# A change to a kernel

A Trainium2 kernel in Tile. Each change is traced through the code before it is run; then its result is given, and at the end why.

## The inputs

From the reference program:

~~~python
D_MODEL = 1024
BATCH = 1
SEQ = 1024
DEPTH = 2
N_MIXERS = 2
HG_HEADS = 8
HG_DK = D_MODEL // HG_HEADS
HG_DV = D_MODEL // HG_HEADS
HG_KDIM = HG_HEADS * HG_DK
HG_VDIM = HG_HEADS * HG_DV
HG_CHUNK = 64
N_HGRN = (DEPTH + 1) // 2
LRU_WIDTH = D_MODEL
LRU_BLOCKS = 4
LRU_BW = LRU_WIDTH // LRU_BLOCKS
CONV_WIDTH = 4
LRU_C = 8.0
N_LRU = DEPTH // 2
D_FF = ((8 * D_MODEL // 3 + 255) // 256) * 256
EPS = 1e-6
kernel_name = "hgrn2_rglru_interleaved_trunk"
_drawn_inputs = setup_inputs
def setup_inputs(seed: int = 0) -> dict:
    key = jax.random.key(seed)
    ks = jax.random.split(key, 24)
    f32 = jnp.float32
    D = D_MODEL
    def nrm(k, shape, fan_in):
        return jax.random.normal(k, shape, f32) * (fan_in ** -0.5)
    x = jax.random.normal(ks[0], (BATCH, SEQ, D), f32)
    norm_mix = 1.0 + 0.02 * jax.random.normal(ks[1], (DEPTH, D), f32)
    norm_ffn = 1.0 + 0.02 * jax.random.normal(ks[2], (DEPTH, D), f32)
    norm_final = 1.0 + 0.02 * jax.random.normal(ks[3], (D,), f32)
    hgrn_w_in = nrm(ks[4], (N_HGRN, D, 2 * HG_KDIM + 2 * HG_VDIM), D)
    hgrn_lb = 0.1 * jax.random.normal(ks[5], (N_HGRN + 1, HG_KDIM), f32)
    hgrn_norm = 1.0 + 0.02 * jax.random.normal(ks[6], (N_HGRN, HG_DV), f32)
    hgrn_w_out = nrm(ks[7], (N_HGRN, HG_VDIM, D), HG_VDIM)
    lru_w_in = nrm(ks[8], (N_LRU, D, 2 * LRU_WIDTH), D)
    lru_conv_w = nrm(ks[9], (N_LRU, CONV_WIDTH, LRU_WIDTH), CONV_WIDTH)
    lru_conv_b = 0.01 * jax.random.normal(ks[10], (N_LRU, LRU_WIDTH), f32)
    lru_wa = nrm(ks[11], (N_LRU, LRU_BLOCKS, LRU_BW, LRU_BW), LRU_BW)
    lru_ba = 0.01 * jax.random.normal(ks[12], (N_LRU, LRU_WIDTH), f32)
    lru_wx = nrm(ks[13], (N_LRU, LRU_BLOCKS, LRU_BW, LRU_BW), LRU_BW)
    lru_bx = 0.01 * jax.random.normal(ks[14], (N_LRU, LRU_WIDTH), f32)
    a0 = jax.random.uniform(ks[15], (N_LRU, LRU_WIDTH), f32, 0.9, 0.999)
    s = a0 ** (1.0 / LRU_C)
    lru_lambda = jnp.log(s) - jnp.log1p(-s)
    lru_w_out = nrm(ks[16], (N_LRU, LRU_WIDTH, D), LRU_WIDTH)
    ffn_w_in = nrm(ks[17], (DEPTH, D, 2 * D_FF), D)
    ffn_w_out = nrm(ks[18], (DEPTH, D_FF, D), D_FF)
    return {"x": x, "norm_mix": norm_mix, "norm_ffn": norm_ffn, "norm_final": norm_final,
            "hgrn_w_in": hgrn_w_in, "hgrn_lb": hgrn_lb, "hgrn_norm": hgrn_norm, "hgrn_w_out": hgrn_w_out,
            "lru_w_in": lru_w_in, "lru_conv_w": lru_conv_w, "lru_conv_b": lru_conv_b,
            "lru_wa": lru_wa, "lru_ba": lru_ba, "lru_wx": lru_wx, "lru_bx": lru_bx,
            "lru_lambda": lru_lambda, "lru_w_out": lru_w_out,
            "ffn_w_in": ffn_w_in, "ffn_w_out": ffn_w_out}
def setup_inputs(seed=0):
    import zlib
    import numpy as np
    out = dict(_drawn_inputs(seed))
    spreads = {}
    factors = {'norm_ffn': 2.933,
     'norm_final': 27.164,
     'hgrn_lb': 6.736,
     'hgrn_norm': 4.136,
     'lru_ba': 200.0,
     'lru_bx': 64.0,
     'lru_conv_b': 8.0,
     'lru_wa': 3.044}
    for name, (base, spread) in spreads.items():
        noise = np.random.default_rng([zlib.crc32(name.encode()), seed]).standard_normal(out[name].shape)
        drawn = base * np.exp(spread * noise) if base else spread * noise
        out[name] = __import__('jax').numpy.asarray(drawn.astype(out[name].dtype))
    for name, factor in factors.items():
        out[name] = (out[name] * factor).astype(out[name].dtype)
    return out
~~~

## The kernel

This version passes the check below.

~~~python
from contextlib import ExitStack
import concourse.bass as bass
import concourse.tile as tile
from concourse import mybir
from concourse.masks import make_identity
from concourse._compat import with_exitstack
F32 = mybir.dt.float32
F32R = mybir.dt.float32r
I32 = mybir.dt.int32
U8 = mybir.dt.uint8
AF = mybir.ActivationFunctionType
ALU = mybir.AluOpType
P = 128
H = 512
EPS = 1e-6
GELU_C = 0.7978845608028654
@with_exitstack
def tile_trunk(
    ctx: ExitStack,
    tc: tile.TileContext,
    x: bass.AP,
    norm_mix: bass.AP,
    norm_ffn: bass.AP,
    norm_final: bass.AP,
    hgrn_w_in: bass.AP,
    hgrn_lb: bass.AP,
    hgrn_norm: bass.AP,
    hgrn_w_out: bass.AP,
    lru_w_in: bass.AP,
    lru_conv_w: bass.AP,
    lru_conv_b: bass.AP,
    lru_wa: bass.AP,
    lru_ba: bass.AP,
    lru_wx: bass.AP,
    lru_bx: bass.AP,
    lru_lambda: bass.AP,
    lru_w_out: bass.AP,
    ffn_w_in: bass.AP,
    ffn_w_out: bass.AP,
    out: bass.AP,
    stop: int = 99,
):
    nc = tc.nc
    _, S, D = x.shape
    KT = D // P
    NHALF = S // H
    CPH = H // P
    DFF = ffn_w_out.shape[1]
    NH = hgrn_w_in.shape[2] // (4 * P)
    NB = lru_wa.shape[1]
    cp = ctx.enter_context(tc.tile_pool(name="const", bufs=1))
    sp = ctx.enter_context(tc.tile_pool(name="work", bufs=2))
    ps = ctx.enter_context(tc.tile_pool(name="psum", bufs=2, space=bass.MemoryType.PSUM))
    BUFS = {"C": 4, "F": 1, "hh": 4, "hl": 4, "raw": 3, "whi": 3, "wlo": 3}
    tt = nc.vector.tensor_tensor
    ts = nc.vector.tensor_scalar
    stt = nc.vector.scalar_tensor_tensor
    act = nc.scalar.activation
    mm = nc.tensor.matmul
    def t2k(tag, name, dtype=F32):
        return sp.tile([P, H], dtype, tag=tag, name=name, bufs=BUFS.get(tag, 2))
    def psb(tag, name):
        return ps.tile([P, H], F32, tag=tag, name=name, bufs={"mm": 4, "lv": 2, "sm": 2}[tag])
    ident = cp.tile([P, P], F32, name="ident")
    make_identity(nc, ident[:])
    ones = cp.tile([P, P], F32, name="ones")
    nc.vector.memset(ones[:], 1.0)
    identi = cp.tile([P, P], U8, name="identi")
    nc.vector.tensor_copy(identi[:], ident[:])
    masks = {}
    for m in (1, 2, 4, 8, 16, 32):
        mf = sp.tile([P, P], F32, tag="dg", name=f"mf{m}")
        nc.gpsimd.memset(mf[:], 0.0)
        v = mf[:].rearrange("p (b h m) -> p b h m", h=2, m=m)[:, :, 1, :]
        nc.gpsimd.memset(v, 1.0)
        nb = P // (2 * m)
        nc.gpsimd.affine_select(
            out=v, in_=v, pattern=[[-2 * m, nb], [0, m]], compare_op=ALU.is_ge, fill=0.0, base=0, channel_multiplier=1
        )
        nc.gpsimd.affine_select(
            out=v, in_=v, pattern=[[2 * m, nb], [0, m]], compare_op=ALU.is_ge, fill=0.0, base=m - 1, channel_multiplier=-1
        )
        mi = cp.tile([P, P], U8, name=f"mask{m}")
        nc.gpsimd.tensor_copy(mi[:], mf[:])
        masks[m] = mi
    xT = [cp.tile([P, S], F32, name=f"xT{d}") for d in range(KT)]
    for t in range(S // P):
        xr = sp.tile([P, D], F32, tag="raw", name=f"xr{t}", bufs=3)
        nc.sync.dma_start(xr[:], x[0, t * P : (t + 1) * P, :])
        for g in range(KT // 4):
            pt = psb("mm", f"ptx{t}_{g}")
            for i in range(4):
                d = 4 * g + i
                nc.tensor.transpose(pt[:, i * P : (i + 1) * P], xr[:, d * P : (d + 1) * P], ident[:])
            for i in range(4):
                d = 4 * g + i
                (nc.vector.tensor_copy if i % 2 else nc.scalar.copy)(
                    xT[d][:, t * P : (t + 1) * P], pt[:, i * P : (i + 1) * P]
                )
    vecs = [
        ("mix", norm_mix.rearrange("l (k p) -> (l k) p", p=P)),
        ("ffn", norm_ffn.rearrange("l (k p) -> (l k) p", p=P)),
        ("fin", norm_final.rearrange("(k p) -> k p", p=P)),
        ("lb", hgrn_lb.rearrange("l (k p) -> (l k) p", p=P)),
        ("hn", hgrn_norm.rearrange("l (k p) -> (l k) p", p=P)),
        ("cw", lru_conv_w.rearrange("j l (k p) -> (j l k) p", p=P)),
        ("cb", lru_conv_b.rearrange("l (k p) -> (l k) p", p=P)),
        ("ba", lru_ba.rearrange("l (k p) -> (l k) p", p=P)),
        ("bx", lru_bx.rearrange("l (k p) -> (l k) p", p=P)),
        ("lam", lru_lambda.rearrange("l (k p) -> (l k) p", p=P)),
    ]
    rows = cp.tile([P, P], F32, name="rows")
    nrows = sum(v.shape[0] for _, v in vecs)
    col = {}
    r0 = 0
    for name, v in vecs:
        nc.scalar.dma_start(rows[r0 : r0 + v.shape[0], :], v)
        col[name] = r0
        r0 += v.shape[0]
    prm_ps = psb("sm", "prm_ps")
    nc.tensor.transpose(prm_ps[:, :nrows], rows[:nrows, :], ident[:nrows, :nrows])
    prm = cp.tile([P, P], F32, name="prm")
    nc.vector.tensor_copy(prm[:, :nrows], prm_ps[:, :nrows])
    def pc(name, i):
        return prm[:, col[name] + i : col[name] + i + 1]
    def pcs(name, i, n):
        return prm[:, col[name] + i : col[name] + i + n]
    def small(name, n=KT):
        return cp.tile([P, n], F32, name=name)
    lbm, lb0, lb1, omlb = small("lbm"), small("lb0"), small("lb1"), small("omlb")
    tt(lbm[:], pcs("lb", 0, KT), pcs("lb", KT, KT), ALU.max)
    tt(lb0[:], pcs("lb", 0, KT), lbm[:], ALU.subtract)
    tt(lb1[:], pcs("lb", KT, KT), lbm[:], ALU.subtract)
    act(lb0[:], lb0[:], AF.Exp)
    act(lb1[:], lb1[:], AF.Exp)
    tt(lb0[:], lb0[:], lb1[:], ALU.add)
    nc.vector.reciprocal(lb0[:], lb0[:])
    tt(omlb[:], lb1[:], lb0[:], ALU.mult)
    sw, sden, ssq, sser = small("sw"), small("sden"), small("ssq"), small("sser")
    nhz, ncz = small("nhz"), small("ncz")
    lam = pcs("lam", 0, KT)
    act(sw[:], lam, AF.Abs)
    act(sw[:], sw[:], AF.Exp, scale=-1.0)
    ts(sden[:], sw[:], 2.0, None, ALU.add)
    nc.vector.reciprocal(sden[:], sden[:])
    tt(sw[:], sw[:], sden[:], ALU.mult)
    tt(ssq[:], sw[:], sw[:], ALU.mult)
    ts(sser[:], ssq[:], 1.0 / 17, 1.0 / 15, ALU.mult, ALU.add)
    for n in (13, 11, 9, 7, 5, 3, 1):
        tt(sser[:], sser[:], ssq[:], ALU.mult)
        ts(sser[:], sser[:], 1.0 / n, None, ALU.add)
    tt(sser[:], sser[:], sw[:], ALU.mult)
    ts(sw[:], lam, -1.0, 0.0, ALU.mult, ALU.max)
    stt(sw[:], sser[:], 2.0, sw[:], ALU.mult, ALU.add)
    ts(nhz[:], sw[:], 4.0, None, ALU.mult)
    ts(ncz[:], sw[:], -8.0, None, ALU.mult)
    def split_w(name, src, shape):
        raw = sp.tile(shape, F32, tag="raw", name=f"raw_{name}", bufs=3)
        nc.sync.dma_start(raw[:], src)
        hi = sp.tile(shape, F32R, tag="whi", name=f"whi_{name}", bufs=3)
        lo = sp.tile(shape, F32R, tag="wlo", name=f"wlo_{name}", bufs=3)
        act(hi[:], raw[:], AF.Copy)
        tt(lo[:], raw[:], hi[:], ALU.subtract)
        return hi, lo
    def w_cols(name, w, c0):
        return split_w(name, w[:, c0 : c0 + P].rearrange("(k p) f -> p k f", p=P), [P, KT, P])
    def w_row(name, w, r):
        return split_w(name, w[r : r + P, :], [P, D])
    def gemm(pt, ops):
        n = len(ops)
        for i, ((wh, wl), (xh, xl)) in enumerate(ops):
            mm(pt, wh, xh, start=(i == 0), stop=False)
            mm(pt, wh, xl, start=False, stop=False)
            mm(pt, wl, xh, start=False, stop=(i == n - 1))
    def rsqrt(name, src, scale, n):
        m = sp.tile([P, n], F32, tag="rs_m", name=f"rm_{name}")
        ts(m[:], src, scale, EPS, ALU.mult, ALU.add)
        yi = sp.tile([P, n], I32, tag="rs_i", name=f"ri_{name}")
        ts(yi[:], m[:].bitcast(I32), -0.5, 1597463007.0, ALU.mult, ALU.add)
        y = yi[:].bitcast(F32)
        for it in range(3):
            a = sp.tile([P, n], F32, tag="rs_a", name=f"ra_{name}_{it}")
            yn = sp.tile([P, n], F32, tag="rs_y", name=f"ry_{name}_{it}")
            tt(a[:], y, y, ALU.mult)
            stt(a[:], a[:], -0.5, m[:], ALU.mult, ALU.mult)
            stt(yn[:], a[:], 1.5, y, ALU.add, ALU.mult)
            y = yn[:]
        return y
    def norm_stats(name, half):
        cs = slice(half * H, (half + 1) * H)
        acc = t2k("F", f"acc_{name}")
        act(acc[:], xT[0][:, cs], AF.Square)
        for d in range(1, KT):
            sq = t2k("A", f"sq_{name}_{d}")
            act(sq[:], xT[d][:, cs], AF.Square)
            tt(acc[:], acc[:], sq[:], ALU.add)
        st = psb("sm", f"st_{name}")
        for i in range(CPH):
            mm(st[:, i : i + 1], acc[:, i * P : (i + 1) * P], ones[:, 0:1], start=True, stop=True)
        return rsqrt(name, st[:, :CPH], 1.0 / D, CPH)
    hcur = {}
    def norm_half(name, wname, wi, half):
        if half == 0:
            hcur["h"] = [sp.tile([P, S], F32R, tag="hnh", name=f"hnh_{name}_{d}", bufs=KT) for d in range(KT)]
            hcur["l"] = [sp.tile([P, S], F32R, tag="hnl", name=f"hnl_{name}_{d}", bufs=KT) for d in range(KT)]
        cs = slice(half * H, (half + 1) * H)
        rs = norm_stats(f"{name}{half}", half)
        bc = psb("sm", f"bc_{name}{half}")
        for i in range(CPH):
            dg = sp.tile([P, P], F32, tag="dg", name=f"dg_{name}{half}_{i}")
            ts(dg[:], ident[:], rs[:, i : i + 1], None, ALU.mult)
            mm(bc[:, i * P : (i + 1) * P], ones[:], dg[:], start=True, stop=True)
        for d in range(KT):
            hn = t2k("B", f"hn_{name}{half}_{d}")
            stt(hn[:], xT[d][:, cs], pc(wname, wi * KT + d), bc[:], ALU.mult, ALU.mult)
            hi, lo = hcur["h"][d][:, cs], hcur["l"][d][:, cs]
            act(hi, hn[:], AF.Copy)
            tt(lo, hn[:], hi, ALU.subtract)
    def hn_ops(ws, half):
        cs = slice(half * H, (half + 1) * H)
        wh, wl = ws
        return [((wh[:, k, :], wl[:, k, :]), (hcur["h"][k][:, cs], hcur["l"][k][:, cs])) for k in range(KT)]
    def out_proj(name, ws, hs, last, after_half=None):
        order = [(d, hf) for hf in range(NHALF) for d in range(KT)] if last else [
            (d, hf) for d in range(KT) for hf in range(NHALF)
        ]
        for d, hf in order:
            po = psb("lv" if not last else "mm", f"po_{name}_{d}_{hf}")
            ds = slice(d * P, (d + 1) * P)
            gemm(po[:], [((w[0][:, ds], w[1][:, ds]), (h[hf][0][:], h[hf][1][:])) for w, h in zip(ws, hs)])
            xs = xT[d][:, hf * H : (hf + 1) * H]
            tt(xs, xs, po[:], ALU.add)
            if last and d == KT - 1 and after_half is not None:
                after_half(hf)
    def split_h(name, src):
        hi = t2k("hh", f"hh_{name}", F32R)
        lo = t2k("hl", f"hl_{name}", F32R)
        act(hi[:], src, AF.Copy)
        tt(lo[:], src, hi[:], ALU.subtract)
        return hi, lo
    def hgrn(after_half):
        w_in, w_out = hgrn_w_in[0], hgrn_w_out[0]
        KD = NH * P
        ats = [cp.tile([P, CPH, P], F32, name=f"at{i}") for i in range(2)]
        for a in ats:
            nc.gpsimd.memset(a[:], 0.0)
        n_at = [0]
        def core(h, half, hd, qt, ft, kt, gt, vt, S0):
            nm = f"{h}_{half}"
            ct = lambda a, c: a[:, c * P : (c + 1) * P]
            at = ats[n_at[0] % 2]
            n_at[0] += 1
            atf = at[:].rearrange("p c t -> p (c t)")
            lv = psb("lv", f"lv0_{nm}")
            for c in range(CPH):
                mm(ct(lv, c), ct(kt, c), ct(qt, c), start=True, stop=True)
            nc.vector.copy_predicated(
                at[:], identi[:].unsqueeze(1).to_broadcast([P, CPH, P]), lv[:].rearrange("p (c t) -> p c t", t=P)
            )
            qp = t2k("D", f"qp_{nm}")
            tt(qp[:], qt[:], ft[:], ALU.mult)
            Tt = t2k("F", f"T_{nm}")
            T, off, m = ft[:], 0, 1
            while m < P:
                lv = psb("lv", f"lv{m}_{nm}")
                if m < 64:
                    for c in range(CPH):
                        mm(ct(lv, c), ct(kt, c), ct(qp, c), start=True, stop=True)
                    nb = P // (2 * m)
                    sel = lambda a: a.rearrange("p c (b h m) -> p c b h m", h=2, m=m)[:, :, :, 1, :]
                    mk = masks[m][:].rearrange("p (b h m) -> p b h m", h=2, m=m)[:, :, 1, :]
                    if m == 1:
                        sq = lambda a: a.rearrange("p c b m -> p c (b m)")
                        mk = mk.rearrange("p b m -> p (b m)").unsqueeze(1).to_broadcast([P, CPH, 64])
                        nc.vector.copy_predicated(
                            at[:].rearrange("p c (b h) -> p c b h", h=2)[:, :, :, 1],
                            mk,
                            lv[:].rearrange("p (c b h) -> p c b h", h=2, c=CPH)[:, :, :, 1],
                        )
                    else:
                        for c in range(CPH):
                            nc.vector.copy_predicated(
                                sel(at[:])[:, c], mk, sel(lv[:].rearrange("p (c t) -> p c t", t=P))[:, c]
                            )
                else:
                    for c in range(CPH):
                        mm(
                            lv[0:64, c * 64 : (c + 1) * 64],
                            kt[:, c * P : c * P + 64],
                            qp[:, c * P + 64 : (c + 1) * P],
                            start=True,
                            stop=True,
                        )
                    nc.vector.tensor_copy(at[0:64, :, 64:P], lv[0:64, : CPH * 64].rearrange("p (c t) -> p c t", t=64))
                n2 = H // (2 * m)
                Tv = T.rearrange("p (n h) -> p n h", h=2)
                qv = qp[:].rearrange("p (n h m) -> p n h m", h=2, m=m)[:, :, 1, :]
                kv = kt[:].rearrange("p (n h m) -> p n h m", h=2, m=m)[:, :, 0, :]
                tt(qv, qv, Tv[:, :, 0:1].to_broadcast([P, n2, m]), ALU.mult)
                tt(kv, kv, Tv[:, :, 1:2].to_broadcast([P, n2, m]), ALU.mult)
                Tn = Tt[:, off : off + n2]
                off += n2
                tt(Tn, Tv[:, :, 0], Tv[:, :, 1], ALU.mult)
                T, m = Tn, 2 * m
            pk = psb("sm", f"pk_{nm}")
            for c in range(CPH):
                nc.tensor.transpose(ct(pk, c), ct(kt, c), ident[:])
            kT = t2k("H", f"kT_{nm}")
            act(kT[:], pk[:], AF.Copy)
            pu = psb("sm", f"pu_{nm}")
            po = psb("mm", f"po_{nm}")
            vs = lambda c: vt[:, c, hd * P : (hd + 1) * P]
            for c in range(CPH):
                mm(ct(pu, c), ct(kT, c), vs(c), start=True, stop=True)
            for c in range(CPH):
                first = half == 0 and c == 0
                mm(ct(po, c), at[:, c, :], vs(c), start=True, stop=first)
                if not first:
                    mm(ct(po, c), ct(qp, c), S0[:], start=False, stop=True)
                if half == NHALF - 1 and c == CPH - 1:
                    continue
                S1 = sp.tile([P, P], F32, tag="S", name=f"S_{nm}_{c}", bufs=3)
                if first:
                    nc.vector.tensor_copy(S1[:], ct(pu, c))
                else:
                    stt(S1[:], S0[:], T[:, c : c + 1], ct(pu, c), ALU.mult, ALU.add)
                S0 = S1
            sq = t2k("A", f"osq_{nm}")
            act(sq[:], po[:], AF.Square)
            ss = sp.tile([P, CPH], F32, tag="ss", name=f"ss_{nm}")
            nc.vector.tensor_reduce(
                ss[:], sq[:].rearrange("p (c v) -> p c v", v=P), mybir.AxisListType.X, ALU.add
            )
            rs = rsqrt(f"o{nm}", ss[:], 1.0 / P, CPH)
            on = t2k("I", f"on_{nm}")
            for c in range(CPH):
                ts(ct(on, c), ct(po, c), rs[:, c : c + 1], None, ALU.mult)
            pt = psb("sm", f"pt_{nm}")
            for c in range(CPH):
                nc.tensor.transpose(ct(pt, c), ct(on, c), ident[:])
            og = t2k("B", f"og_{nm}")
            stt(og[:], pt[:], pc("hn", 0), gt[:], ALU.mult, ALU.mult)
            return split_h(f"o{nm}", og[:]), S0
        def silu_from(tag, name, pt):
            sg = t2k("A", f"sg_{name}")
            act(sg[:], pt[:], AF.Sigmoid)
            o = t2k(tag, f"sl_{name}")
            tt(o[:], sg[:], pt[:], ALU.mult)
            return o
        for hp in range(NH // 2):
            c0 = 2 * KD + hp * 2 * P
            wv = []
            for kk in range(2):
                src = w_in[kk * H : (kk + 1) * H, c0 : c0 + 2 * P].rearrange("(k p) f -> p k f", p=P)
                wv.append(split_w(f"v{hp}_{kk}", src, [P, KT // 2, 2 * P]))
            vts = []
            for half in range(NHALF):
                vt = sp.tile([P, CPH, 2 * P], F32, tag="vt", name=f"vt_{hp}_{half}")
                for c2 in range(CPH // 2):
                    pv = psb("mm", f"pv_{hp}_{half}_{c2}")
                    for cc in range(2):
                        t0 = half * H + (2 * c2 + cc) * P
                        gemm(
                            pv[:, cc * 2 * P : (cc + 1) * 2 * P],
                            [
                                (
                                    (hcur["h"][k][:, t0 : t0 + P], hcur["l"][k][:, t0 : t0 + P]),
                                    (wv[k // 4][0][:, k % 4, :], wv[k // 4][1][:, k % 4, :]),
                                )
                                for k in range(KT)
                            ],
                        )
                    act(vt[:, 2 * c2 : 2 * c2 + 2, :], pv[:].rearrange("p (c f) -> p c f", c=2), AF.Copy)
                vts.append(vt)
            hs = []
            for hd in range(2):
                h = 2 * hp + hd
                wf = w_cols(f"f{h}", w_in, KD + h * P)
                wq = w_cols(f"q{h}", w_in, h * P)
                wg = w_cols(f"g{h}", w_in, 3 * KD + h * P)
                S0 = None
                hh = []
                for half in range(NHALF):
                    nm = f"{h}_{half}"
                    pf = psb("mm", f"pf_{nm}")
                    gemm(pf[:], hn_ops(wf, half))
                    kt = t2k("C", f"k_{nm}")
                    ft = t2k("E", f"f_{nm}")
                    act(kt[:], pf[:], AF.Sigmoid, scale=-1.0)
                    ts(kt[:], kt[:], omlb[:, h : h + 1], None, ALU.mult)
                    ts(ft[:], kt[:], -1.0, 1.0, ALU.mult, ALU.add)
                    pq = psb("mm", f"pq_{nm}")
                    gemm(pq[:], hn_ops(wq, half))
                    qt = silu_from("B", f"q{nm}", pq)
                    pg = psb("mm", f"pg_{nm}")
                    gemm(pg[:], hn_ops(wg, half))
                    gt = silu_from("G", f"g{nm}", pg)
                    o, S0 = core(h, half, hd, qt, ft, kt, gt, vts[half], S0)
                    hh.append(o)
                hs.append(hh)
            ws = [w_row(f"ho{hp}_{i}", w_out, (2 * hp + i) * P) for i in range(2)]
            last = hp == NH // 2 - 1
            out_proj(f"h{hp}", ws, hs, last, after_half)
    def lru(after_half):
        w_in, w_out = lru_w_in[0], lru_w_out[0]
        W = lru_wa.shape[1] * lru_wa.shape[2]
        TB = lru_wa.shape[2] // P
        for n in range(NB):
            ucs, uch = [], []
            for i in range(TB):
                c = n * TB + i
                wu = w_cols(f"u{c}", w_in, W + c * P)
                uc_halves, ucs_halves = [], []
                prev = None
                for half in range(NHALF):
                    nm = f"{c}_{half}"
                    pu = psb("mm", f"pu_{nm}")
                    gemm(pu[:], hn_ops(wu, half))
                    up = sp.tile([P, H + 3], F32, tag="vt", name=f"up_{nm}")
                    if prev is None:
                        nc.vector.memset(up[:, 0:3], 0.0)
                    else:
                        nc.vector.tensor_copy(up[:, 0:3], prev[:, H : H + 3])
                    act(up[:, 3 : H + 3], pu[:], AF.Copy)
                    prev = up
                    uc = t2k("C", f"uc_{nm}")
                    ts(uc[:], up[:, 0:H], pc("cw", c), pc("cb", c), ALU.mult, ALU.add)
                    for tap in range(1, 4):
                        stt(uc[:], up[:, tap : tap + H], pc("cw", tap * KT + c), uc[:], ALU.mult, ALU.add)
                    uc_halves.append(uc)
                    ucs_halves.append(split_h(f"uc{nm}", uc[:]))
                ucs.append(uc_halves)
                uch.append(ucs_halves)
            hs = []
            wab = []
            for gname, w in (("a", lru_wa[0]), ("x", lru_wx[0])):
                wab.append(
                    split_w(f"{gname}{n}", w[n].rearrange("(k p) f -> p k f", p=P), [P, TB, TB * P])
                )
            for i in range(TB):
                c = n * TB + i
                wy = w_cols(f"y{c}", w_in, c * P)
                state = None
                hh = []
                for half in range(NHALF):
                    nm = f"{c}_{half}"
                    gates = []
                    for gi, bname in enumerate(("ba", "bx")):
                        pg = psb("lv", f"pg{gi}_{nm}")
                        wh, wl = wab[gi]
                        sl = slice(i * P, (i + 1) * P)
                        gemm(
                            pg[:],
                            [((wh[:, k, sl], wl[:, k, sl]), (uch[k][half][0][:], uch[k][half][1][:])) for k in range(TB)],
                        )
                        g = t2k("A" if gi else "E", f"gt{gi}_{nm}")
                        act(g[:], pg[:], AF.Sigmoid, bias=pc(bname, c))
                        gates.append(g)
                    r, ig = gates
                    py = psb("mm", f"py_{nm}")
                    gemm(py[:], hn_ops(wy, half))
                    y2 = t2k("G", f"y2_{nm}")
                    act(y2[:], py[:], AF.Square)
                    ts(y2[:], y2[:], 0.044715, 1.0, ALU.mult, ALU.add)
                    tt(y2[:], y2[:], py[:], ALU.mult)
                    act(y2[:], y2[:], AF.Tanh, scale=GELU_C)
                    stt(y2[:], y2[:], 1.0, py[:], ALU.add, ALU.mult)
                    th = t2k("D", f"th_{nm}")
                    act(th[:], r[:], AF.Tanh, scale=nhz[:, c : c + 1])
                    act(r[:], r[:], AF.Exp, scale=ncz[:, c : c + 1])
                    stt(th[:], r[:], 1.0, th[:], ALU.add, ALU.mult)
                    a = t2k("F", f"a_{nm}")
                    ts(a[:], th[:], -1.0, 1.0, ALU.mult, ALU.add)
                    stt(th[:], a[:], 1.0, th[:], ALU.add, ALU.mult)
                    act(th[:], th[:], AF.Sqrt)
                    tt(ig[:], ig[:], ucs[i][half][:], ALU.mult)
                    tt(th[:], th[:], ig[:], ALU.mult)
                    hsn = t2k("H", f"hs_{nm}")
                    nc.vector.tensor_tensor_scan(
                        hsn[:], a[:], th[:], 0.0 if state is None else state[:, H - 1 : H], ALU.mult, ALU.add
                    )
                    state = hsn
                    my = t2k("I", f"my_{nm}")
                    stt(my[:], hsn[:], 0.5, y2[:], ALU.mult, ALU.mult)
                    hh.append(split_h(f"my{nm}", my[:]))
                hs.append(hh)
            ws = [w_row(f"lo{n}_{i}", w_out, (n * TB + i) * P) for i in range(TB)]
            out_proj(f"l{n}", ws, hs, n == NB - 1, after_half)
    def ffn(l, after_half):
        w_in, w_out = ffn_w_in[l], ffn_w_out[l]
        G = 2
        NG = DFF // (G * P)
        for g in range(NG):
            hs = []
            for i in range(G):
                f = g * G + i
                wg = w_cols(f"fg{l}_{f}", w_in, f * P)
                wu = w_cols(f"fu{l}_{f}", w_in, DFF + f * P)
                hh = []
                for half in range(NHALF):
                    nm = f"{l}_{f}_{half}"
                    pg = psb("mm", f"pfg_{nm}")
                    gemm(pg[:], hn_ops(wg, half))
                    pu = psb("mm", f"pfu_{nm}")
                    gemm(pu[:], hn_ops(wu, half))
                    sl = t2k("A", f"fsl_{nm}")
                    act(sl[:], pg[:], AF.Silu)
                    hv = t2k("B", f"fh_{nm}")
                    tt(hv[:], sl[:], pu[:], ALU.mult)
                    hh.append(split_h(f"f{nm}", hv[:]))
                hs.append(hh)
            ws = [w_row(f"fo{l}_{g}_{i}", w_out, (g * G + i) * P) for i in range(G)]
            out_proj(f"f{l}_{g}", ws, hs, g == NG - 1, after_half)
    def final_half(half):
        cs = slice(half * H, (half + 1) * H)
        rs = norm_stats(f"fin{half}", half)
        xw = []
        for d in range(KT):
            ts(xT[d][:, cs], xT[d][:, cs], pc("fin", d), None, ALU.mult)
        for i in range(CPH):
            t0 = half * H + i * P
            ot = sp.tile([P, D], F32, tag="raw", name=f"ot{half}_{i}", bufs=3)
            for g in range(KT // 4):
                pt = psb("mm", f"ptf{half}_{i}_{g}")
                for j in range(4):
                    nc.tensor.transpose(pt[:, j * P : (j + 1) * P], xT[4 * g + j][:, t0 : t0 + P], ident[:])
                if g % 2:
                    ts(ot[:, g * H : (g + 1) * H], pt[:], rs[:, i : i + 1], None, ALU.mult)
                else:
                    act(ot[:, g * H : (g + 1) * H], pt[:], AF.Copy, scale=rs[:, i : i + 1])
            nc.sync.dma_start(out[0, t0 : t0 + P, :], ot[:])
    def dump():
        for d in range(KT):
            nc.sync.dma_start(out[0, d * P : (d + 1) * P, :], xT[d][:])
    for half in range(NHALF):
        norm_half("n0", "mix", 0, half)
    phases = [
        (hgrn, lambda hf: norm_half("n1", "ffn", 0, hf)),
        (lambda ah: ffn(0, ah), lambda hf: norm_half("n2", "mix", 1, hf)),
        (lru, lambda hf: norm_half("n3", "ffn", 1, hf)),
        (lambda ah: ffn(1, ah), final_half),
    ]
    for i, (ph, ah) in enumerate(phases):
        if i == stop:
            dump()
            return
        ph(ah if i + 1 != stop else None)
_INS = [
    "x", "norm_mix", "norm_ffn", "norm_final", "hgrn_w_in", "hgrn_lb", "hgrn_norm", "hgrn_w_out",
    "lru_w_in", "lru_conv_w", "lru_conv_b", "lru_wa", "lru_ba", "lru_wx", "lru_bx", "lru_lambda",
    "lru_w_out", "ffn_w_in", "ffn_w_out",
]
_OUTS = [((1, 1024, 1024), "float32")]
def kernel(**inputs):
    import numpy as _np
    import concourse.bacc as _bacc
    import concourse.tile as _tile
    from concourse import mybir as _mybir
    from concourse.bass_utils import run_bass_kernel_spmd as _run
    nc = _bacc.Bacc("TRN2", target_bir_lowering=False, num_devices=1)
    arrays, args = {}, []
    for name in _INS:
        a = _np.ascontiguousarray(inputs[name])
        arrays[f"in_{name}_dram"] = a
        args.append(nc.dram_tensor(f"in_{name}_dram", a.shape, _mybir.dt.from_np(a.dtype), kind="ExternalInput").ap())
    for i, (shape, dtype) in enumerate(_OUTS):
        dt = _mybir.dt.from_np(_np.dtype(dtype))
        args.append(nc.dram_tensor(f"out_{i}_dram", shape, dt, kind="ExternalOutput").ap())
    with _tile.TileContext(nc) as tc:
        tile_trunk(tc, *args)
    r = _run(nc, [arrays], core_ids=[0])
    return r.results[0]["out_0_dram"]
~~~

## The check

Each version is built for the chip and then run in the instruction-level simulator with its race detector on. The run must end, and the outputs must be finite and agree with the reference within bounds. A version can fail by a data race, a semaphore race, a deadlock, NaN or inf, wrong values, a read of memory that it has not written, or a refusal by the build. The simulator fills memory that was never written with NaN and refuses most reads of bytes that still belong to an earlier tile. Tile gives a tile its slot at its first write; tiles of one tag take their slots in the order in which the code first writes them, while other ready work may be reordered; a deadlock over slots is found when the kernel is built.

## Change 1, to the kernel above

~~~diff
--- before.py
+++ after.py
@@ -14,6 +14,7 @@
 H = 512
 EPS = 1e-6
 GELU_C = 0.7978845608028654
+G_LV, G_PK, G_PU, G_PO, LAG = 1300.0, 1000.0, 1500.0, 5500.0, 1000.0
 @with_exitstack
 def tile_trunk(
     ctx: ExitStack,
@@ -65,8 +66,8 @@
     make_identity(nc, ident[:])
     ones = cp.tile([P, P], F32, name="ones")
     nc.vector.memset(ones[:], 1.0)
-    identi = cp.tile([P, P], U8, name="identi")
-    nc.vector.tensor_copy(identi[:], ident[:])
+    identi = cp.tile([P, CPH, P], U8, name="identi")
+    nc.vector.tensor_copy(identi[:], ident[:].unsqueeze(1).to_broadcast([P, CPH, P]))
     masks = {}
     for m in (1, 2, 4, 8, 16, 32):
         mf = sp.tile([P, P], F32, tag="dg", name=f"mf{m}")
@@ -80,8 +81,8 @@
         nc.gpsimd.affine_select(
             out=v, in_=v, pattern=[[2 * m, nb], [0, m]], compare_op=ALU.is_ge, fill=0.0, base=m - 1, channel_multiplier=-1
         )
-        mi = cp.tile([P, P], U8, name=f"mask{m}")
-        nc.gpsimd.tensor_copy(mi[:], mf[:])
+        mi = cp.tile([P, CPH, P], U8, name=f"mask{m}")
+        nc.vector.tensor_copy(mi[:], mf[:].unsqueeze(1).to_broadcast([P, CPH, P]))
         masks[m] = mi
     xT = [cp.tile([P, S], F32, name=f"xT{d}") for d in range(KT)]
     for t in range(S // P):
@@ -109,7 +110,7 @@
         ("bx", lru_bx.rearrange("l (k p) -> (l k) p", p=P)),
         ("lam", lru_lambda.rearrange("l (k p) -> (l k) p", p=P)),
     ]
-    rows = cp.tile([P, P], F32, name="rows")
+    rows = sp.tile([P, P], F32, tag="dg", name="rows")
     nrows = sum(v.shape[0] for _, v in vecs)
     col = {}
     r0 = 0
@@ -166,12 +167,21 @@
         return split_w(name, w[:, c0 : c0 + P].rearrange("(k p) f -> p k f", p=P), [P, KT, P])
     def w_row(name, w, r):
         return split_w(name, w[r : r + P, :], [P, D])
+    def pe(ins):
+        return tc.keep_in_program_order(ins)
     def gemm(pt, ops):
         n = len(ops)
         for i, ((wh, wl), (xh, xl)) in enumerate(ops):
             mm(pt, wh, xh, start=(i == 0), stop=False)
             mm(pt, wh, xl, start=False, stop=False)
             mm(pt, wl, xh, start=False, stop=(i == n - 1))
+    def gemm_gen(pt, ops):
+        n = len(ops)
+        for i, ((wh, wl), (xh, xl)) in enumerate(ops):
+            pe(mm(pt, wh, xh, start=(i == 0), stop=False))
+            pe(mm(pt, wh, xl, start=False, stop=False))
+            pe(mm(pt, wl, xh, start=False, stop=(i == n - 1)))
+            yield
     def rsqrt(name, src, scale, n):
         m = sp.tile([P, n], F32, tag="rs_m", name=f"rm_{name}")
         ts(m[:], src, scale, EPS, ALU.mult, ALU.add)
@@ -245,86 +255,84 @@
         for a in ats:
             nc.gpsimd.memset(a[:], 0.0)
         n_at = [0]
-        def core(h, half, hd, qt, ft, kt, gt, vt, S0):
+        state = {}
+        def core(h, half, hd, qt, ft, kt, gt, vt, sink, flags):
             nm = f"{h}_{half}"
             ct = lambda a, c: a[:, c * P : (c + 1) * P]
             at = ats[n_at[0] % 2]
             n_at[0] += 1
-            atf = at[:].rearrange("p c t -> p (c t)")
             lv = psb("lv", f"lv0_{nm}")
             for c in range(CPH):
-                mm(ct(lv, c), ct(kt, c), ct(qt, c), start=True, stop=True)
-            nc.vector.copy_predicated(
-                at[:], identi[:].unsqueeze(1).to_broadcast([P, CPH, P]), lv[:].rearrange("p (c t) -> p c t", t=P)
-            )
+                pe(mm(ct(lv, c), ct(kt, c), ct(qt, c), start=True, stop=True))
+            nc.vector.copy_predicated(at[:], identi[:], lv[:].rearrange("p (c t) -> p c t", t=P))
             qp = t2k("D", f"qp_{nm}")
             tt(qp[:], qt[:], ft[:], ALU.mult)
+            yield G_LV
             Tt = t2k("F", f"T_{nm}")
             T, off, m = ft[:], 0, 1
             while m < P:
                 lv = psb("lv", f"lv{m}_{nm}")
                 if m < 64:
                     for c in range(CPH):
-                        mm(ct(lv, c), ct(kt, c), ct(qp, c), start=True, stop=True)
-                    nb = P // (2 * m)
-                    sel = lambda a: a.rearrange("p c (b h m) -> p c b h m", h=2, m=m)[:, :, :, 1, :]
-                    mk = masks[m][:].rearrange("p (b h m) -> p b h m", h=2, m=m)[:, :, 1, :]
+                        pe(mm(ct(lv, c), ct(kt, c), ct(qp, c), start=True, stop=True))
                     if m == 1:
-                        sq = lambda a: a.rearrange("p c b m -> p c (b m)")
-                        mk = mk.rearrange("p b m -> p (b m)").unsqueeze(1).to_broadcast([P, CPH, 64])
-                        nc.vector.copy_predicated(
-                            at[:].rearrange("p c (b h) -> p c b h", h=2)[:, :, :, 1],
-                            mk,
-                            lv[:].rearrange("p (c b h) -> p c b h", h=2, c=CPH)[:, :, :, 1],
-                        )
+                        sel = lambda a: a.rearrange("p (b h) -> p b h", h=2)[:, :, 1]
                     else:
-                        for c in range(CPH):
-                            nc.vector.copy_predicated(
-                                sel(at[:])[:, c], mk, sel(lv[:].rearrange("p (c t) -> p c t", t=P))[:, c]
-                            )
+                        sel = lambda a: a.rearrange("p (b h m) -> p b h m", h=2, m=m)[:, :, 1, :]
+                    flat = lambda a: a[:].rearrange("p c t -> p (c t)")
                 else:
                     for c in range(CPH):
-                        mm(
-                            lv[0:64, c * 64 : (c + 1) * 64],
-                            kt[:, c * P : c * P + 64],
-                            qp[:, c * P + 64 : (c + 1) * P],
-                            start=True,
-                            stop=True,
+                        pe(
+                            mm(
+                                lv[0:64, c * 64 : (c + 1) * 64],
+                                kt[:, c * P : c * P + 64],
+                                qp[:, c * P + 64 : (c + 1) * P],
+                                start=True,
+                                stop=True,
+                            )
                         )
-                    nc.vector.tensor_copy(at[0:64, :, 64:P], lv[0:64, : CPH * 64].rearrange("p (c t) -> p c t", t=64))
                 n2 = H // (2 * m)
                 Tv = T.rearrange("p (n h) -> p n h", h=2)
                 qv = qp[:].rearrange("p (n h m) -> p n h m", h=2, m=m)[:, :, 1, :]
                 kv = kt[:].rearrange("p (n h m) -> p n h m", h=2, m=m)[:, :, 0, :]
+                tt(kv, kv, Tv[:, :, 1:2].to_broadcast([P, n2, m]), ALU.mult)
                 tt(qv, qv, Tv[:, :, 0:1].to_broadcast([P, n2, m]), ALU.mult)
-                tt(kv, kv, Tv[:, :, 1:2].to_broadcast([P, n2, m]), ALU.mult)
                 Tn = Tt[:, off : off + n2]
                 off += n2
                 tt(Tn, Tv[:, :, 0], Tv[:, :, 1], ALU.mult)
+                if m < 64:
+                    nc.vector.copy_predicated(sel(flat(at)), sel(flat(masks[m])), sel(lv[:]))
+                else:
+                    nc.scalar.copy(at[0:64, :, 64:P], lv[0:64, : CPH * 64].rearrange("p (c t) -> p c t", t=64))
                 T, m = Tn, 2 * m
+                yield G_LV
             pk = psb("sm", f"pk_{nm}")
             for c in range(CPH):
-                nc.tensor.transpose(ct(pk, c), ct(kt, c), ident[:])
+                pe(nc.tensor.transpose(ct(pk, c), ct(kt, c), ident[:]))
             kT = t2k("H", f"kT_{nm}")
             act(kT[:], pk[:], AF.Copy)
+            yield G_PK
             pu = psb("sm", f"pu_{nm}")
-            po = psb("mm", f"po_{nm}")
             vs = lambda c: vt[:, c, hd * P : (hd + 1) * P]
+            Ss = [state.get(h)]
             for c in range(CPH):
-                mm(ct(pu, c), ct(kT, c), vs(c), start=True, stop=True)
+                pe(mm(ct(pu, c), ct(kT, c), vs(c), start=True, stop=True))
             for c in range(CPH):
-                first = half == 0 and c == 0
-                mm(ct(po, c), at[:, c, :], vs(c), start=True, stop=first)
-                if not first:
-                    mm(ct(po, c), ct(qp, c), S0[:], start=False, stop=True)
                 if half == NHALF - 1 and c == CPH - 1:
                     continue
-                S1 = sp.tile([P, P], F32, tag="S", name=f"S_{nm}_{c}", bufs=3)
-                if first:
+                S1 = sp.tile([P, P], F32, tag="S", name=f"S_{nm}_{c}", bufs=6)
+                if Ss[-1] is None:
                     nc.vector.tensor_copy(S1[:], ct(pu, c))
                 else:
-                    stt(S1[:], S0[:], T[:, c : c + 1], ct(pu, c), ALU.mult, ALU.add)
-                S0 = S1
+                    stt(S1[:], Ss[-1][:], T[:, c : c + 1], ct(pu, c), ALU.mult, ALU.add)
+                Ss.append(S1)
+            state[h] = Ss[-1]
+            yield G_PU
+            po = psb("mm", f"po_{nm}")
+            for c in range(CPH):
+                pe(mm(ct(po, c), at[:, c, :], vs(c), start=True, stop=Ss[c] is None))
+                if Ss[c] is not None:
+                    pe(mm(ct(po, c), ct(qp, c), Ss[c][:], start=False, stop=True))
             sq = t2k("A", f"osq_{nm}")
             act(sq[:], po[:], AF.Square)
             ss = sp.tile([P, CPH], F32, tag="ss", name=f"ss_{nm}")
@@ -333,21 +341,49 @@
             )
             rs = rsqrt(f"o{nm}", ss[:], 1.0 / P, CPH)
             on = t2k("I", f"on_{nm}")
-            for c in range(CPH):
-                ts(ct(on, c), ct(po, c), rs[:, c : c + 1], None, ALU.mult)
+            tt(
+                on[:].rearrange("p (c v) -> p c v", v=P),
+                po[:].rearrange("p (c v) -> p c v", v=P),
+                rs.unsqueeze(2).to_broadcast([P, CPH, P]),
+                ALU.mult,
+            )
+            flags["tail"] = True
+            yield G_PO
             pt = psb("sm", f"pt_{nm}")
             for c in range(CPH):
-                nc.tensor.transpose(ct(pt, c), ct(on, c), ident[:])
+                pe(nc.tensor.transpose(ct(pt, c), ct(on, c), ident[:]))
             og = t2k("B", f"og_{nm}")
             stt(og[:], pt[:], pc("hn", 0), gt[:], ALU.mult, ALU.mult)
-            return split_h(f"o{nm}", og[:]), S0
+            sink[half] = split_h(f"o{nm}", og[:])
         def silu_from(tag, name, pt):
             sg = t2k("A", f"sg_{name}")
             act(sg[:], pt[:], AF.Sigmoid)
             o = t2k(tag, f"sl_{name}")
             tt(o[:], sg[:], pt[:], ALU.mult)
             return o
-        for hp in range(NH // 2):
+        cores = []
+        clock = [0.0]
+        def step(c):
+            try:
+                c[1] = clock[0] + next(c[0])
+            except StopIteration:
+                cores.remove(c)
+        def tick(ns):
+            clock[0] += ns
+            for c in cores[:2]:
+                if c[1] <= clock[0] and (c is cores[0] or cores[0][2]["tail"]):
+                    step(c)
+        def drain(n=0):
+            while len(cores) > n:
+                step(cores[0])
+        def drain_tail(n=0):
+            for c in cores[: max(len(cores) - n, 0)]:
+                while c in cores and not c[2]["tail"]:
+                    step(c)
+        def gemm_t(pt, ops, ns):
+            for _ in gemm_gen(pt, ops):
+                tick(ns)
+        def values(hp):
             c0 = 2 * KD + hp * 2 * P
             wv = []
             for kk in range(2):
@@ -355,12 +391,12 @@
                 wv.append(split_w(f"v{hp}_{kk}", src, [P, KT // 2, 2 * P]))
             vts = []
             for half in range(NHALF):
-                vt = sp.tile([P, CPH, 2 * P], F32, tag="vt", name=f"vt_{hp}_{half}")
+                vt = None
                 for c2 in range(CPH // 2):
                     pv = psb("mm", f"pv_{hp}_{half}_{c2}")
                     for cc in range(2):
                         t0 = half * H + (2 * c2 + cc) * P
-                        gemm(
+                        gemm_t(
                             pv[:, cc * 2 * P : (cc + 1) * 2 * P],
                             [
                                 (
@@ -369,38 +405,77 @@
                                 )
                                 for k in range(KT)
                             ],
+                            327,
                         )
+                    if vt is None:
+                        drain_tail(1 - half)
+                        vt = sp.tile([P, CPH, 2 * P], F32, tag="vt", name=f"vt_{hp}_{half}")
                     act(vt[:, 2 * c2 : 2 * c2 + 2, :], pv[:].rearrange("p (c f) -> p c f", c=2), AF.Copy)
                 vts.append(vt)
-            hs = []
+            return vts
+        def unit(h, half, hd, ws, vt, sink):
+            wf, wq, wg = ws
+            nm = f"{h}_{half}"
+            pf = psb("mm", f"pf_{nm}")
+            gemm_t(pf[:], hn_ops(wf, half), 648)
+            drain_tail(1)
+            kt = t2k("C", f"k_{nm}")
+            ft = t2k("E", f"f_{nm}")
+            act(kt[:], pf[:], AF.Sigmoid, scale=-1.0)
+            ts(kt[:], kt[:], omlb[:, h : h + 1], None, ALU.mult)
+            ts(ft[:], kt[:], -1.0, 1.0, ALU.mult, ALU.add)
+            pq = psb("mm", f"pq_{nm}")
+            gemm_t(pq[:], hn_ops(wq, half), 648)
+            qt = silu_from("B", f"q{nm}", pq)
+            pg = psb("mm", f"pg_{nm}")
+            gemm_t(pg[:], hn_ops(wg, half), 648)
+            drain(1)
+            gt = silu_from("G", f"g{nm}", pg)
+            flags = {"tail": False}
+            cores.append([core(h, half, hd, qt, ft, kt, gt, vt, sink, flags), clock[0] + LAG, flags])
+        def out_heads(name, heads, sinks, last):
+            ws = [w_row(f"ho{h}", w_out, h * P) for h in heads]
+            order = [(d, hf) for hf in range(NHALF) for d in range(KT)] if last else [
+                (d, hf) for d in range(KT) for hf in range(NHALF)
+            ]
+            for d, hf in order:
+                if last:
+                    while cores and hf not in sinks[-1]:
+                        drain(len(cores) - 1)
+                po = psb("mm", f"ho_{name}_{d}_{hf}")
+                ds = slice(d * P, (d + 1) * P)
+                gemm_t(
+                    po[:],
+                    [
+                        ((w[0][:, ds], w[1][:, ds]), (s[hf][0][:], s[hf][1][:]))
+                        for w, s in zip(ws, sinks)
+                    ],
+                    648,
+                )
+                xs = xT[d][:, hf * H : (hf + 1) * H]
+                tt(xs, xs, po[:], ALU.add)
+                if last and d == KT - 1 and after_half is not None:
+                    after_half(hf)
+        todo = []
+        for hp in range(NH // 2):
+            vts = values(hp)
             for hd in range(2):
                 h = 2 * hp + hd
-                wf = w_cols(f"f{h}", w_in, KD + h * P)
-                wq = w_cols(f"q{h}", w_in, h * P)
-                wg = w_cols(f"g{h}", w_in, 3 * KD + h * P)
-                S0 = None
-                hh = []
+                ws = [w_cols(f"{n}{h}", w_in, c0 + h * P) for n, c0 in (("f", KD), ("q", 0), ("g", 3 * KD))]
+                sink = {}
                 for half in range(NHALF):
-                    nm = f"{h}_{half}"
-                    pf = psb("mm", f"pf_{nm}")
-                    gemm(pf[:], hn_ops(wf, half))
-                    kt = t2k("C", f"k_{nm}")
-                    ft = t2k("E", f"f_{nm}")
-                    act(kt[:], pf[:], AF.Sigmoid, scale=-1.0)
-                    ts(kt[:], kt[:], omlb[:, h : h + 1], None, ALU.mult)
-                    ts(ft[:], kt[:], -1.0, 1.0, ALU.mult, ALU.add)
-                    pq = psb("mm", f"pq_{nm}")
-                    gemm(pq[:], hn_ops(wq, half))
-                    qt = silu_from("B", f"q{nm}", pq)
-                    pg = psb("mm", f"pg_{nm}")
-                    gemm(pg[:], hn_ops(wg, half))
-                    gt = silu_from("G", f"g{nm}", pg)
-                    o, S0 = core(h, half, hd, qt, ft, kt, gt, vts[half], S0)
-                    hh.append(o)
-                hs.append(hh)
-            ws = [w_row(f"ho{hp}_{i}", w_out, (2 * hp + i) * P) for i in range(2)]
-            last = hp == NH // 2 - 1
-            out_proj(f"h{hp}", ws, hs, last, after_half)
+                    unit(h, half, hd, ws, vts[half], sink)
+                todo.append((h, sink))
+                if hd == 0 and len(todo) == 3:
+                    while not (0 in todo[1][1] and 1 in todo[1][1]):
+                        drain(len(cores) - 1)
+                    (a, sa), (b, sb) = todo[:2]
+                    out_heads(f"{hp}", [a, b], [sa, sb], False)
+                    todo = todo[2:]
+        (a, sa), (b, sb) = todo
+        out_heads("a", [a], [sa], False)
+        out_heads("b", [b], [sb], True)
+        drain()
     def lru(after_half):
         w_in, w_out = lru_w_in[0], lru_w_out[0]
         W = lru_wa.shape[1] * lru_wa.shape[2]
~~~

### Trace

**1. Inventory, in diff order.**
- Constants `G_LV, G_PK, G_PU, G_PO, LAG`: pacing numbers only.
- `identi` and `mask{m}` grow to `[P, CPH, P]` U8; the mask copies move to the vector engine.
- `rows` moves from the const pool to tag `dg` (2 slots).
- `pe()` and `gemm_gen()` keep matmuls in program order and yield once per operand pair.
- `core` becomes a generator: predicated copies take flat views and come after the products, the 64-block copy moves to the scalar engine, `S` gets 6 slots, `po` moves after the state updates, and `on` is one broadcast product.
- Scheduler `step/tick/drain/drain_tail`, `values`, `unit`, `out_heads`: the order of code among tags `mm`, `lv`, `sm`, `F`, `vt`, `A` to `I` changes. Except for the last head pair, whose output tile was in `mm` already, the output tile moves from `lv` to `mm`.

**2. Masks and `rows`.** Flat 512 columns split as `(b h m)` give b = 512/(2m). For m = 16 that is 16 blocks, four per 128-column chunk, so no block crosses a chunk. Destination, mask and `lv` go through the same `sel`. For m = 1 each is [P, 256]. `sel` reads `m` before `T, m = Tn, 2 * m`. `rows` follows mf32 in `dg`, and only its 121 written rows are read (16+16+8+16+1+32+8+8+8+8). Values agree.

**3. Space, in bytes per partition.** Const: ident and ones 1024, identi 512, masks 3072, xT 32768, prm 512, ten smalls 320, at 4096, giving 42304. Work: A, B, D, E, G, H, I 28672; C 8192; F 2048; hh and hl 16384; raw, whi, wlo 36864; vt 8192; dg 1024; hnh and hnl 65536; S 3072; ss 64; rs_* 256; together 170304. The total is 212608 against about 212,800. It fits by about 200 bytes on the printed tiles; any further reservation by the builder is not shown.

**4. Operands.** `nc.scalar.copy` reads PSUM partitions 0–63 and writes fp32 SBUF, and ScalarE may read PSUM. The broadcast `on` product has one PSUM input (`po`); `rs` is in SBUF. The Trainium skill's PSUM page allows VectorE one PSUM tensor input, so this is legal. Swapping the `kv` and `qv` products changes nothing: they write different tiles and both read `Tv`.

**5. Does one core's `Tt` meet the next in tag `F`, which has one slot?** `tick` steps the second core only when `cores[0][2]["tail"]` holds. The tail flag is set in the `po` step, after the last `T[:, c : c + 1]` read in the `G_PU` step. Between cores, `F` is free in time.

**6. Is there another user of `F` while a core is half emitted?** `norm_stats` takes `acc = t2k("F", ...)`. It is reached through `after_half(hf)` inside `out_heads("b", [b], [sb], True)`. The guard there is
`while cores and hf not in sinks[-1]: drain(len(cores) - 1)`.
For hf = 0 it needs only core (7,0) to have finished. Where does core (7,1) stand? That must be counted.

**7. Core pace in ticks of 648.** LAG 1000 takes 2 ticks. G_LV 1300 takes 3, since 2 × 648 = 1296 is short. G_PK takes 2, G_PU 3, G_PO 9. From its append, a free core runs lv0 at tick 2, m = 1 at 5, 2 at 8, 4 at 11, 8 at 14, 16 at 17, 32 at 20, 64 at 23, pk at 26, pu at 28, po with tail at 31, and pt with its end at 40.

**8. What is in `cores` when head 7 begins?** At hp = 3, hd = 0, `todo` holds heads 4, 5, 6, so `out_heads` runs 16 gemms of two ticks, 32 ticks in all. Core (6,0), which had 24 ticks during unit (6,1), reaches its tail about 7 ticks in. (6,1) then runs, and ends about 13 ticks into unit (7,0). So (7,0) is appended to an empty list.

**9. Unit (7,1) and head "a".** Unit (7,1) gives 24 ticks, so (7,0) has done m = 64; `drain(1)` finds one core and does nothing. (7,1) is appended. `out_heads("a", ...)` has one operand pair per gemm: 16 ticks. (7,0) runs pk at a-tick 2, pu at 4, po at 7, and its end at 16. At a-tick 7 the tail flag lets (7,1) run lv0 in the same call. Then m = 1 comes at a-tick 10, m = 2 at 13, m = 4 at 16. `Tt` of (7,1) was first written at a-tick 10.

**10. Head "b", half 0.** `sinks[-1]` already holds key 0, so nothing drains. Eight gemms give eight ticks, 17 to 24 in the same count: m = 8 at 19, m = 16 at 22; m = 32 would come at 25. At d = 7 `after_half(0)` is called with (7,1) stopped after m = 16. Its m = 32, m = 64, pk and pu steps are not yet in the code stream, and all read or lead to reads of `Tt`.

**11. Do the tags close a cycle?** `norm_half("n1", ...)` is emitted there:
- `act(acc[:], xT[0][:, cs], AF.Square)` is the first write of `acc` in `F`. The only slot belongs to `Tt` of (7,1) until its last reader, `stt(S1[:], Ss[-1][:], T[:, c : c + 1], ct(pu, c), ...)`.
- That reader needs `pu_7_1`, tag `sm`.
- `st_n10`, also `sm`, comes earlier in the code: `psb("sm", f"st_{name}")`, written by matmuls on `acc`. `pk_7_1` and `pu_7_1` come only in the drain for hf = 1.
- Tiles of one tag are first written in code order, so `pu_7_1` cannot be written before `st_n10`.

Thus acc waits for Tt's release, the release for pu, pu for st, and st for acc.

**12. Can reordering escape?** The norm matmuls are not passed through `pe`, so they may move among other work, but `st` still needs `acc`. The m = 32 and 64 steps use `lv`; they do not release `Tt`. The second `sm` slot does not help, because the obstacle is first-write order, not slot count. A different tick phase would matter only if (7,1) were before m = 1 or past pu. The count puts it five levels in, with (7,0)'s tail flag fixing its start, so a shift of a tick or two leaves it in the same window.

**13. Remaining places.** `vt` is taken after `drain_tail(1 - half)`, so the cores that read the slot it takes have emitted their `vs` reads. `at` alternates over two tiles, and core u+2 starts after core u's tail. Each `sink` entry is filled before the gemm that reads it: head 5 before heads 4 and 5 go out, head 6 before "a", entry 1 of head 7 by the guard inside "b".

**14. Weighing.** Arithmetic and operands hold, and the space sum fits narrowly. The cycle `acc` (F) → `Tt` → `pu_7_1` (sm) → `st_n10` (sm) → `acc` follows from the code order on every schedule, and would be met when the kernel is built. The forecast is a deadlock over slots.

Verdict before the run: it deadlocks (chance of passing: 5 in 100).

### Result

The version deadlocked.

~~~text
DeadlockException: Deadlock detected!
Tile whi_fg0_1_6044 (needed by I-6046, InstActivation from kernel.py::163) is waiting for a slot of tag 'whi' of pool 'work' (bufs=3); all of that tag's slots are held by whi_fg0_0_5916, whi_fu0_0_5922, whi_ho7_5531.
Tile acc_n10_5609 (needed by I-5610, InstActivation from kernel.py::202) is waiting for a slot of tag 'F' of pool 'work' (bufs=1); all of that tag's slots are held by T_7_1_5459.
Tile sq_n10_3_5617 (needed by I-5618, InstActivation from kernel.py::205) is waiting for a slot of tag 'A' of pool 'work' (bufs=2); all of that tag's slots are held by sq_n10_1_5611, sq_n10_2_5614.
Tile raw_fo0_0_1_6176 (needed by I-6177, InstDMACopy from kernel.py::160) is waiting for a slot of tag 'raw' of pool 'work' (bufs=3); all of that tag's slots are held by raw_fg0_1_6042, raw_fo0_0_0_6170, raw_fu0_1_6048.
If the tiles on a line above must be live at the same time, raise bufs= for their tag or give some of them another tag.
  line 644, in kernel: with _tile.TileContext(nc) as tc:
~~~

## Why change 1 failed

Another version passed the same check. Against the failing version:

~~~diff
--- before.py
+++ after.py
@@ -52,7 +52,7 @@
     cp = ctx.enter_context(tc.tile_pool(name="const", bufs=1))
     sp = ctx.enter_context(tc.tile_pool(name="work", bufs=2))
     ps = ctx.enter_context(tc.tile_pool(name="psum", bufs=2, space=bass.MemoryType.PSUM))
-    BUFS = {"C": 4, "F": 1, "hh": 4, "hl": 4, "raw": 3, "whi": 3, "wlo": 3}
+    BUFS = {"acc": 1, "C": 4, "F": 1, "hh": 4, "hl": 4, "raw": 3, "whi": 3, "wlo": 3}
     tt = nc.vector.tensor_tensor
     ts = nc.vector.tensor_scalar
     stt = nc.vector.scalar_tensor_tensor
@@ -198,7 +198,7 @@
         return y
     def norm_stats(name, half):
         cs = slice(half * H, (half + 1) * H)
-        acc = t2k("F", f"acc_{name}")
+        acc = t2k("acc", f"acc_{name}")
         act(acc[:], xT[0][:, cs], AF.Square)
         for d in range(1, KT):
             sq = t2k("A", f"sq_{name}_{d}")
@@ -251,7 +251,7 @@
     def hgrn(after_half):
         w_in, w_out = hgrn_w_in[0], hgrn_w_out[0]
         KD = NH * P
-        ats = [cp.tile([P, CPH, P], F32, name=f"at{i}") for i in range(2)]
+        ats = [sp.tile([P, CPH, P], F32, tag="C", name=f"at{i}", bufs=BUFS["C"]) for i in range(2)]
         for a in ats:
             nc.gpsimd.memset(a[:], 0.0)
         n_at = [0]
~~~

Tag `F` has one slot, shared by `Tt` in `core` and `acc` in `norm_stats`. Change 1 turns `core` into a generator, so `after_half(0)` inside `out_heads("b", [b], [sb], True)` runs with core (7,1) only part written: the guard `hf not in sinks[-1]` asks for half 0 alone. Ticks put (7,1) after m = 16, with `T_7_1` live.

The message names this half: `acc_n10` waits for `F`, held by `T_7_1`. `sq_n10_1` and `sq_n10_2` hold tag `A` behind it; the `whi` and `raw` lines look like later work queued up.

The return edge is not printed and is likely this: the last reader of `T_7_1`, `stt(S1[:], Ss[-1][:], T[:, c : c + 1], ...)`, needs `pu_7_1` of tag `sm`; `st_n10`, same tag, comes earlier in code and needs `acc`. The rule is the check's: first writes of one tag follow code order.

The earlier kernel shared `F` too, but each `core` ran to its end before `out_proj`.

Hunks 1 and 2 give `acc` its own tag, a cure. It costs 2048 bytes where the trace's sum left about 200; hunk 3 frees 4096 by putting `ats` in `C`.

On a chip. The build stops while the instructions are being ordered, so no program exists and nothing reaches a chip.

The trace in hindsight. Step 11 decided it, on the tick count of steps 7 to 10. Recounted: in head "a" core (7,0) reaches its tail at tick 7, so (7,1) writes lv0 at 7 and m = 1, 2, 4 at 10, 13, 16; then m = 8 at 19, m = 16 at 22, and m = 32 would be due at 25, one past the call at 24. The space sum, 42304 + 170304 = 212608, also recounts.

The result settles the `F` half of the cycle; the `sm` half stays the trace's inference, since no `sm` wait is printed. The message does not give the size of the margin of step 3. The trace named no second fault.

To carry over. When straight code becomes a generator that other code interrupts, find each point where a half-written body is left, and check that nothing written there takes a single-slot tag whose tile the body still reads through another shared tag.
